# A change to a kernel

A Trainium2 kernel in raw Bass. Each change is traced through the code before it is run; then its result is given, and at the end why.

## The inputs

From the reference program:

~~~python
D_MODEL = 1024
BATCH = 1
SEQ = 256
DEPTH = 2
DEC_BATCH = 1
DEC_SEQ = 256
PAST_LEN = 128
SSD_EXPAND = 2
D_INNER = SSD_EXPAND * D_MODEL
SSD_HEAD_DIM = 64
SSD_HEADS = D_INNER // SSD_HEAD_DIM
SSD_GROUPS = 8
SSD_STATE = 128
SSD_CHUNK = 128
D_CONV = 5
GN = SSD_GROUPS * SSD_STATE
CONV_DIM = D_INNER + 2 * GN
ATTN_HEAD_DIM = 64
HEADS_PER_GROUP = 8
DILATION_GROUPS = ((128, 1), (512, 4), (2048, 16))
ATTN_HEADS = HEADS_PER_GROUP * len(DILATION_GROUPS)
ATTN_WIDTH = ATTN_HEADS * ATTN_HEAD_DIM
ATTN_OUT_WIDTH = HEADS_PER_GROUP * ATTN_HEAD_DIM
REL_BUCKETS = 32
REL_MAX_DISTANCE = 1024
PEER_HEADS = 8
PEER_N_KEYS = 128
PEER_EXPERTS = PEER_N_KEYS * PEER_N_KEYS
PEER_KEY_DIM = 256
PEER_HALF = PEER_KEY_DIM // 2
PEER_TOPK = 16
PEER_TOKEN_BLOCK = 128
RMS_EPS = 1e-6
OFF_XBC = D_INNER
OFF_DT = OFF_XBC + CONV_DIM
OFF_Q = OFF_DT + 2 * SSD_HEADS
OFF_K = OFF_Q + ATTN_WIDTH
OFF_V = OFF_K + ATTN_WIDTH
OFF_GATE = OFF_V + ATTN_WIDTH
_drawn_inputs = setup_inputs
def setup_inputs(seed: int = 0) -> dict:
    key = jax.random.key(seed)
    ks = jax.random.split(key, 24)
    f32 = jnp.float32
    nrm = lambda k, shape, scale: jax.random.normal(k, shape, f32) * scale
    dt0 = jnp.exp(jax.random.uniform(ks[7], (DEPTH, 2, SSD_HEADS), f32, np.log(1e-3), np.log(1e-1)))
    return {
        'x_prompt': nrm(ks[0], (BATCH, SEQ, D_MODEL), 1.0),
        'x_sample': nrm(ks[1], (DEC_BATCH, DEC_SEQ, D_MODEL), 1.0),
        'rel_bias': nrm(ks[2], (REL_BUCKETS, ATTN_HEADS), 0.5),
        'norm1_w': 1.0 + nrm(ks[3], (DEPTH, D_MODEL), 0.05),
        'w_in': nrm(ks[4], (DEPTH, D_MODEL, IN_COLS), D_MODEL ** -0.5),
        'conv_w': nrm(ks[5], (DEPTH, D_CONV, CONV_DIM), D_CONV ** -0.5),
        'conv_b': nrm(ks[6], (DEPTH, CONV_DIM), 0.01),
        'A_log': jnp.log(jax.random.uniform(ks[8], (DEPTH, 2, SSD_HEADS), f32, 1.0, 16.0)),
        'dt_bias': dt0 + jnp.log(-jnp.expm1(-dt0)),
        'D_skip': 1.0 + nrm(ks[9], (DEPTH, SSD_HEADS), 0.1),
        'ssd_norm_w': 1.0 + nrm(ks[10], (DEPTH, D_INNER), 0.05),
        'w_ssd_out': nrm(ks[11], (DEPTH, D_INNER, D_MODEL), D_INNER ** -0.5),
        'w_attn_out': nrm(ks[12], (DEPTH, ATTN_OUT_WIDTH, D_MODEL), ATTN_OUT_WIDTH ** -0.5),
        'w_out': nrm(ks[13], (DEPTH, D_MODEL, D_MODEL), D_MODEL ** -0.5),
        'norm2_w': 1.0 + nrm(ks[14], (DEPTH, D_MODEL), 0.05),
        'w_query': nrm(ks[15], (DEPTH, D_MODEL, PEER_HEADS * PEER_KEY_DIM), D_MODEL ** -0.5),
        'sub_keys': nrm(ks[16], (DEPTH, 2, PEER_N_KEYS, PEER_HALF), PEER_HALF ** -0.5),
        'expert_u': nrm(ks[17], (DEPTH, PEER_EXPERTS, D_MODEL), D_MODEL ** -0.5),
        'expert_v': nrm(ks[18], (DEPTH, PEER_EXPERTS, D_MODEL), PEER_HEADS ** -0.5),
        'final_norm_w': 1.0 + nrm(ks[19], (D_MODEL,), 0.05),
    }
def setup_inputs(seed=0):
    import zlib
    import numpy as np
    out = dict(_drawn_inputs(seed))
    spreads = {}
    factors = {}
    for name, (base, spread) in spreads.items():
        noise = np.random.default_rng([zlib.crc32(name.encode()), seed]).standard_normal(out[name].shape)
        drawn = base * np.exp(spread * noise) if base else spread * noise
        out[name] = __import__('jax').numpy.asarray(drawn.astype(out[name].dtype))
    for name, factor in factors.items():
        out[name] = (out[name] * factor).astype(out[name].dtype)
    return out
~~~

## The kernel

This version passes the check below. Parts that the changes do not touch are left out, as marked.

~~~python
from contextlib import ExitStack
import numpy as np
import concourse.bass as bass
from concourse import mybir
F32 = mybir.dt.float32
BF16 = mybir.dt.bfloat16
U32 = mybir.dt.uint32
U16 = mybir.dt.uint16
ALU = mybir.AluOpType
ACT = mybir.ActivationFunctionType
AX = mybir.AxisListType.X
P = 128
D = 1024
KD = D // P
SEQ = 256
NSEQ = 2
NT = 4
DEPTH = 2
PASSES = DEPTH * NSEQ
D_INNER = 2048
GROUPS = 8
RH = 4
HD = 64
SSD_HEADS = 32
CONV = 5
CONV_DIM = D_INNER + 2 * GROUPS * P
ATTN_WIDTH = 1536
NG = 3
WINDOWS = ((128, 1), (512, 4), (2048, 16))
REL_BUCKETS = 32
REL_MAX = 1024
PH = 8
TOPK = 16
SLOTS_T = PH * TOPK
SLOTS_P = 2 * SLOTS_T
ROWS = 4
COLS = 4
CANDS = ROWS * TOPK + (TOPK - ROWS) * COLS
EXPERTS = 16384
PIECES = 21
EPS = 1e-6
OFF_XBC = D_INNER
OFF_DT = OFF_XBC + CONV_DIM
OFF_Q = OFF_DT + 2 * SSD_HEADS
OFF_K = OFF_Q + ATTN_WIDTH
OFF_V = OFF_K + ATTN_WIDTH
OFF_GATE = OFF_V + ATTN_WIDTH
NEG = -1e30
UNIT = KD * P
RING = 6
UNITS = ([("ssd", g, j) for g in range(GROUPS) for j in range(6)] + [("att", i, j) for i in range(4) for j in range(9)]
         + [("mrg", c, j) for c in range(8) for j in range(5)] + [("out", 0, j) for j in range(8)]
         + [None] * 2 + [("qry", 0, j) for j in range(16)])
SLOT = {u: n % RING for n, u in enumerate(UNITS) if u}
UNITS = [u for u in UNITS if u]
NU = len(UNITS)
ORDER = {u: n for n, u in enumerate(UNITS)}
IN_SLOT = [[u for u in UNITS if SLOT[u] == s] for s in range(RING)]
RUNS = []
# ... lines 60 to 65 left out
RUN_OF = {u: run for run in RUNS for u in run}
FROM_SLOT = [[run for run in RUNS if SLOT[run[0]] == s] for s in range(RING)]
LAG = 3
AHEAD = 6
U_AGAIN = AHEAD + 1
V_AGAIN = AHEAD + LAG + 1
PLACES = U_AGAIN + V_AGAIN
STEP = pow(V_AGAIN, -1, PLACES)
DIAGS = 5
HID = 16
BEHIND = 3.0
REST = PIECES - PH
EACH = {"norm": 20.0, "ssd": 42.5, "att": 57.0, "mrg": 20.0, "out": 31.0, "norm2": 14.0, "query": 4.8, "route": 3.0}
TIMES = {"norm": 1, "ssd": GROUPS, "att": 4, "mrg": 8, "out": 1, "norm2": 1, "query": 2 * PH + 1, "route": REST}
AT = {}
END = 0.0
for phase in EACH:
    AT[phase] = END
    END += EACH[phase] * TIMES[phase]
PARTS = [(0, 0, 0, 4), (0, 0, 4, 8)] + [(m, t, 0, 8) for m in range(PASSES) for t in range(2) if m or t]
PIECES_OF = {4: 8, 8: 10}
def part_of(p, k):
    t, h = k // SLOTS_T, k % SLOTS_T // TOPK
    return next(n for n, (m, tile, lo, hi) in enumerate(PARTS) if (m, tile) == (p, t) and lo <= h < hi)
BESIDE = [("norm", 0, 1, 8, 60), ("ssd", 0, 2, 22, 80), ("ssd", 2, GROUPS, 70, 50), ("att", 0, 4, 65, 15), ("mrg", 0, 8, 42, 5),
          ("out", 0, 1, 11, 0), ("norm2", 0, 1, 5, 100), ("query", 0, 3, 7, 0), ("query", 3, 10, 6, 0), ("query", 10, 2 * PH + 1, 6, 100), ("route", 0, REST, 14, 100)]
LAST_ON_DVE = 3
EARLY = [("query", 14, 17, 3, 100), ("route", 0, REST, 7, 100)]
FEWER = {"ssd": 4, "att": 4, "mrg": 2}
def deal(table):
    return [(AT[phase] + EACH[phase] * (first + (last - first) * (i + 1) / ticks),
             (i + 1) * percent // 100 > i * percent // 100) for phase, first, last, ticks, percent in table for i in range(ticks)]
BESIDE_1 = [(name, lo, hi, n - (FEWER.get(name, 0) if lo != 0 or name != "ssd" else 0), q) for name, lo, hi, n, q in BESIDE]
DEALT = [deal(EARLY), deal(BESIDE_1)] + [deal(BESIDE)] * (PASSES - 2)
assert len(DEALT[0]) + len(DEALT[1]) == len(DEALT[2]) == SLOTS_P
PLAN = [[(0, k, due) for k, (due, _) in enumerate(DEALT[0])],
        [(0, len(DEALT[0]) + k, due) for k, (due, _) in enumerate(DEALT[1])]]
PLAN += [[(m - 1, k, due) for k, (due, _) in enumerate(DEALT[m])] for m in range(2, PASSES)]
ON_PE = [[pe and k < SLOTS_P - LAST_ON_DVE for k, (_, pe) in enumerate(dealt)] for dealt in [DEALT[0] + DEALT[1]] + DEALT[2:]]
EARLY_AT = 12
LATE_PIECES = [(), (0,), (1,), (2,), (), (3,), (4,), (), (5,), (6,), (7,), (), (8,), (9,), (), ()]
LATE_STEPS = 4
LAST_ROUTE = 48
FINALS = {64: (0, 0), 68: (0, 1), 140: (1, 0)}
def place(name, i=0, f=0.0):
    return AT[name] + EACH[name] * (i + f)
def sum_on_pe(p, k):
    if p == PASSES - 1:
        return True
    return ON_PE[p][k]
PE_SLOTS = [[k for k in range(SLOTS_P) if sum_on_pe(p, k)] for p in range(PASSES)]
def pe_sums(p, k):
    return sum(len(PE_SLOTS[q]) for q in range(p)) + sum(1 for s in PE_SLOTS[p] if s <= k)
def dve_sums(p, k):
    return p * SLOTS_P + k + 1 - pe_sums(p, k)
def sums_after(k):
    return list(range(SLOTS_P - LAG - 1, SLOTS_P)) if k == SLOTS_P - 1 else [k - LAG] if k >= LAG else []
PW_N1, PW_N2, PW_CONV = 0, 8, 16
PW_DTB = PW_CONV + GROUPS * 32
PW_ALOG = PW_DTB + 64
PW_KEYS = PW_ALOG + 64
PW_WDT = PW_KEYS + 256
PW = PW_WDT + KD * 64
C_ID, C_LE, C_GE, C_ONE, C_MF, C_MB, C_I16 = 0, 128, 256, 384, 512, 640, 768
CW = C_I16 + 16
RW = 2 * SEQ
BW = SEQ + P
def t5_bucket(rel):
    half = REL_BUCKETS // 2
    exact = half // 2
    n = np.abs(rel)
    large = exact + (np.log(np.maximum(n, 1) / exact) / np.log(REL_MAX / exact) * (half - exact)).astype(np.int32)
    large = np.minimum(large, half - 1)
    return np.where(rel > 0, half, 0) + np.where(n < exact, n, large)
def constants():
    c = np.zeros((P, CW), np.float32)
    i = np.arange(P)
    c[:, C_ID:C_ID + P] = np.eye(P)
    c[:, C_LE:C_LE + P] = i[:, None] <= i[None, :]
    c[:, C_GE:C_GE + P] = i[:, None] >= i[None, :]
    c[:, C_ONE:C_ONE + P] = 1.0
    c[:, C_MF:C_MF + P] = np.where(i[None, :] >= i[:, None], 0.0, NEG)
    c[:, C_MB:C_MB + P] = np.where(i[None, :] <= i[:, None], 0.0, NEG)
    c[:, C_I16:C_I16 + 16] = np.arange(16)
    return c
def bias_constants():
    d = np.arange(RW) - (SEQ - 1)
    hot = (t5_bucket(d)[None, :] == np.arange(REL_BUCKETS)[:, None]).astype(np.float32)
    mask = np.full((NG * 8, RW), NEG, np.float32)
    for g, (win, dil) in enumerate(WINDOWS):
        ok = (d % dil == 0) & (np.abs(d // dil) <= (win // 2) // dil)
        mask[g * 8:(g + 1) * 8, ok] = 0.0
    out = np.zeros((56, RW), np.float32)
    out[0:32] = hot
    out[32:56] = mask
    return out
class Count:
    def __init__(self, sem, per_pass):
        self.sem, self.per_pass = sem, per_pass
    def at(self, m, n):
        return m * self.per_pass + n
def spread(ap, axis, n):
    s = ap.unsqueeze(axis)
    shape = list(s.shape)
    shape[axis] = n
    return s.broadcast_to(shape)
def together(mixer, tick, late=0.0):
    for m in range(PASSES):
        todo = list(PLAN[m])
        for where in mixer(m):
            while todo and todo[0][2] + late <= where:
                tick(*todo.pop(0)[:2])
        while todo:
            tick(*todo.pop(0)[:2])
def build(nc, x_prompt, x_sample, consts, biases, rel, par, w_ssd, w_att, w_mrg, w_out, w_qry, w_uv,
          w_n2, w_final, y_prompt, y_sample):
    with ExitStack() as ctx:
        def sb(name, shape, dt=F32):
            return ctx.enter_context(nc.sbuf_tensor(name, shape, dt))
        def sem(name):
            return ctx.enter_context(nc.semaphore(name))
        def count(name, per_pass):
            return Count(sem(name), per_pass)
        a_dram = nc.dram_tensor("a_rows", [2, SSD_HEADS, SEQ], F32).ap()
        r_dram = nc.dram_tensor("bias_rows", [NG * 8, RW], F32).ap()
        bias_dram = nc.dram_tensor("bias_tiles", [4, P, 6, BW], F32).ap()
        banks = ctx.enter_context(nc.psum_tensor("banks", [P, 6, 512], F32))
        sums = ctx.enter_context(nc.psum_tensor("sums", [P, 2, 512], F32))
        def pb(i, n=512):
            return banks[:, i, 0:n]
        def pb2(i):
            return banks[:, i:i + 2, :].rearrange("p b d -> p (b d)")
        def sum_banks(p, t):
            return banks[:, 0:2, :] if p == PASSES - 1 and t else sums[:, :, :]
        ctx.enter_context(nc.sbuf_tensor("ahead", [P, 32], F32))
# ... lines 201 to 208 left out
        WORDS = 10816
        arena = sb("arena", [P, WORDS])
        pr = sb("pr", [P, PW])
        cst = sb("cst", [P, CW])
        stat = sb("stat", [P, 64])
        idx = sb("idx", [P, 2, SLOTS_T], U32)
        gate = sb("gate", [P, 2, SLOTS_T])
        hid = sb("hid", [P, HID])
        gelu = sb("gelu", [P, HID])
        wgt = sb("wgt", [P, HID])
        diag = [sb(f"diag{n}", [P, P]) for n in range(DIAGS)]
        def row_of(n):
            first = n * STEP % PLACES
            return rows_all[:, first * D:(first + 2) * D]
        late_keys = sb("late_keys", [P, 4 * SLOTS_T])
        iota16 = sb("iota16", [P, 16], BF16)
        ident = cst[:, C_ID:C_ID + P]
        le = cst[:, C_LE:C_LE + P]
        ge = cst[:, C_GE:C_GE + P]
        ones = cst[:, C_ONE:C_ONE + P]
        used = [0]
        def cut(*shape, dt=F32):
            n = 1
            for s in shape:
# ... lines 233 to 248 left out
        first = row_of(AHEAD)
        rel_w, hot_rel, mask_rel, row_rel = first[:, 3 * RW:3 * RW + NG * 8], first[:, 0:RW], first[:, RW:2 * RW], first[:, 2 * RW:3 * RW]
        used[0] = 0
        aBC = cut(2, RH, SEQ)
# ... lines 253 to 255 left out
        E = cut(RH, 6 * P)
        Eb = E.rearrange("p r (k c) -> p r k c", c=P)
# ... lines 258 to 264 left out
        CBs = cut(2 * SEQ)
# ... lines 266 to 273 left out
        def conv_out(g, j):
            return cxa[j] if j < 2 else cxb[g % 2][j - 2]
# ... lines 276 to 283 left out
        BM = cut(6, BW)
# ... lines 285 to 290 left out
            def part(*shape, dt=F32):
                n = 1
                for s in shape:
                    n *= s
                words = n if dt in (F32, U32) else (n + 1) // 2
                v = whole[:, at[0]:at[0] + words]
                at[0] += words
                v = v if dt is F32 else v.bitcast(dt)
                if len(shape) == 1:
                    return v
                names = " ".join(f"d{i}" for i in range(len(shape)))
                return v.rearrange(f"p ({names}) -> p {names}", **{f"d{i}": s for i, s in enumerate(shape)})
# ... lines 303 to 332 left out
        iota_ok, rel_mm, row_ok = sem("iota_ok"), sem("rel_mm"), sem("row_ok")
        par_in = sem("par_in")
        n_ss, n_ms, n_sqrt, n_rs, n_xn, n_xn1, n_tr, hT_ok = (count(n, k) for n, k in (
            ("n_ss", 4), ("n_ms", 2), ("n_sqrt", 2), ("n_rs", 2), ("n_xn", 2), ("n_xn1", 2), ("n_tr", 8), ("hT_ok", 8)))
        dt_mm, dt_ax, dt_u, dt_w, dt_ln, dt_a, dt_c, dt_l, dt_cs, dt_T = (count(n, k) for n, k in (
            ("dt_mm", 1), ("dt_ax", 1), ("dt_u", 2), ("dt_w", 1), ("dt_ln", 1), ("dt_a", 1), ("dt_c", 1), ("dt_l", 1),
            ("dt_cs", 1), ("dt_T", 2)))
        dt_v = count("dt_v", 9)
        aT_out, bc_in = count("aT_out", 16), count("bc_in", 16 * GROUPS)
        masked, ex, added, m_ok = (count(n, k * GROUPS) for n, k in (("masked", 2), ("ex", 4), ("added", 1), ("m_ok", 2)))
        c_acc, c_tap, c_ok, c_s = (count(n, k * GROUPS) for n, k in (("c_acc", 4), ("c_tap", 12), ("c_ok", 4), ("c_s", 4)))
        z_s, cb_mm, cb_ev, xt_mm, xt_ok, y_mm, y_v, y3_ok, sq_ok, y_ok, sq_sum = (count(n, k * GROUPS) for n, k in (
            ("z_s", 1), ("cb_mm", 1), ("cb_ev", 1), ("xt_mm", 1), ("xt_ok", 1), ("y_mm", 1), ("y_v", 2), ("y3_ok", 1),
            ("sq_ok", 1), ("y_ok", 2), ("sq_sum", 1)))
        r_mm, r_ms, r_sq, r_ok = (count(n, 1) for n in ("r_mm", "r_ms", "r_sq", "r_ok"))
        bm_in = count("bm_in", 16 * 4)
        p_ev, vt_mm, vt_ok, s_mm, s_v, s_nm, p_x, p_r, p_f, t_mm, t_ev, o_mm, o_ok = (count(n, 4 * k) for n, k in (
            ("p_ev", 6), ("vt_mm", 1), ("vt_ok", 2), ("s_mm", 4), ("s_v", 4), ("s_nm", 4), ("p_x", 4), ("p_r", 1),
            ("p_f", 4), ("t_mm", 6), ("t_ev", 6), ("o_mm", 1), ("o_ok", 1)))
# ... lines 352 to 362 left out
        def used_up(m, name, i, j):
            return unit.at(m, ORDER[name, i, j] + 1)
        def loaded(e, m, u):
            run = RUN_OF[u]
            s = SLOT[run[0]]
            e.wait_ge(w_in[s], 16 * (m * len(FROM_SLOT[s]) + FROM_SLOT[s].index(run) + 1))
        def ring_of(u):
            return ring_all[:, SLOT[u] * UNIT:(SLOT[u] + 1) * UNIT]
        def summed(e, n):
            p, k = n // SLOTS_P, n % SLOTS_P
            if sum_on_pe(p, k):
                e.wait_ge(v_pe, pe_sums(p, k))
            else:
                e.wait_ge(v_dve, dve_sums(p, k))
        @block.sync
        def _(sp):
            sp.dma_start(cst[:, :], consts).then_inc(cst_in, 16)
            sp.dma_start(x[:, 0:2, :], x_prompt.rearrange("b (t p) d -> p (b t) d", p=P)).then_inc(x_in, 16)
            sp.dma_start(pr[:, :], par[0]).then_inc(par_in, 16)
            sp.dma_start(x[:, 2:4, :], x_sample.rearrange("b (t p) d -> p (b t) d", p=P)).then_inc(x_in1, 16)
            def free(m, u):
                there = IN_SLOT[SLOT[u]]
                n = there.index(u)
                return unit.at(m if n else m - 1, ORDER[there[n - 1]] + 1) if m or n else 0
            def load(m, run):
                name, i, j = run[0]
                l = m // 2
                s = SLOT[run[0]]
                used = max(free(m, u) for u in run)
                if used:
                    sp.wait_ge(unit.sem, used)
                src = {"ssd": lambda: w_ssd[l, i], "att": lambda: w_att[l, i], "mrg": lambda: w_mrg[l, i],
                       "out": lambda: w_out[l], "qry": lambda: w_qry[l]}[name]()
                cols = UNIT * len(run) - (512 if run[-1][0] == "mrg" and run[-1][2] == 4 else 0)
                sp.dma_start(ring_all[:, s * UNIT:s * UNIT + cols], src[:, j * UNIT:j * UNIT + cols]).then_inc(w_in[s], 16)
            for m in range(PASSES):
                for run in RUNS:
# ... lines 400 to 411 left out
        def _(pool):
# ... lines 413 to 415 left out
            for hp in range(4):
                for j in range(2):
                    src = bass.AP(tensor=r_dram.tensor, offset=(2 * hp + j) * RW + P - 1, ap=[[8 * RW, NG], [-1, P], [1, BW]])
                    dst = bias_dram[hp, :, 3 * j:3 * j + 3, :].rearrange("q g k -> g q k")
                    pool.dma_start(dst, src).then_inc(bias_out, 16)
            def mixer(m):
                def decay_rows(g):
                    src = spread(a_dram[:, g * RH:(g + 1) * RH, :].rearrange("d h t -> d (h t)"), 0, P)
                    pool.dma_start(aBC.rearrange("p d h t -> p d (h t)"), src).then_inc(bc_in.sem, 16)
                if m:
                    yield place("ssd", 0, 0.3)
                    late_norm_rows(m - 1)
                yield place("ssd", 0, 0.5)
                pool.wait_ge(dt_T.sem, dt_T.at(m, 2))
                if m:
                    pool.wait_ge(bc_in.sem, bc_in.at(m, 0))
# ... lines 432 to 439 left out
                def bias_tiles(hp):
                    pool.dma_start(BM, bias_dram[hp]).then_inc(bm_in.sem, 16)
# ... lines 442 to 453 left out
            def norm_rows(m, t):
                pool.dma_start(xn2[:, t, :], w_n2[m // 2].partition_broadcast(P)).then_inc(n2_in.sem, 16)
            def late_norm_rows(m):
                if m:
                    pool.wait_ge(u_done, SLOTS_P * m)
                norm_rows(m, 1)
            def gather(n):
                p, k = n // SLOTS_P, n % SLOTS_P
                t, s = k // SLOTS_T, k % SLOTS_T
                if k == 0 or part_of(p, k) != part_of(p, k - 1):
                    pool.wait_ge(i_ok, part_of(p, k) + 1)
                if n >= U_AGAIN:
                    pool.wait_ge(u_done, n - U_AGAIN + 1)
                if n >= V_AGAIN:
                    summed(pool, n - V_AGAIN)
                nc.gpsimd.indirect_dma_start(
                    out=row_of(n), out_offset=None, in_=w_uv,
                    in_offset=bass.IndirectOffsetOnAxis(ap=idx[:, t, s:s + 1], axis=0)).then_inc(g_in[n % V_AGAIN], 16)
            def tick(p, k):
                n = p * SLOTS_P + k
                if n == 0:
                    for first in range(AHEAD):
                        gather(first)
                if n + AHEAD < PASSES * SLOTS_P:
                    gather(n + AHEAD)
# ... lines 479 to 490 left out
            def project(m, name, i, j, out, rhs, start=True, stop=True, k0=0, n=KD):
                w = ring_of((name, i, j))
                loaded(pe, m, (name, i, j))
                for k in range(n):
                    mm = pe.matmul(out, w[:, k * P:(k + 1) * P], rhs[:, k0 + k, :], start=start and k == 0,
                                   stop=stop and k == n - 1)
                mm.then_inc(unit.sem, 1)
            def mixer(m):
                def norm(w):
                    for t in range(2):
                        if t:
                            pe.wait_ge(n_xn1.sem, n_xn1.at(m, w + 1))
                        else:
                            pe.wait_ge(n_xn.sem, n_xn.at(m, w + 1))
                        for half in range(2):
                            for k in range(4):
                                kk = 4 * half + k
                                mm = pe.transpose(pb(2 * t + half)[:, k * P:(k + 1) * P], xn[t][:, kk * P:(kk + 1) * P], ident)
                            mm.then_inc(n_tr.sem, 1)
                    pe.wait_ge(hT_ok.sem, hT_ok.at(m, 4 * w + 4))
# ... lines 511 to 604 left out
                    def scores(qt):
                        if qt == 0:
                            pe.wait_ge(p_ev.sem, p_ev.at(m, 6 * hp + 6))
                        else:
                            pe.wait_ge(s_v.sem, s_v.at(m, 4 * hp + 2))
                        for g in range(NG):
                            for j in range(2):
                                hd = slice(64 * j, 64 * j + 64)
                                mm = pe.matmul(pb2(2 + 2 * j)[:, g * SEQ:(g + 1) * SEQ], qk[2 * g][hd, qt * P:(qt + 1) * P],
                                               qk[2 * g + 1][hd, :], start=True, stop=True)
                                if g == NG - 1:
                                    mm.then_inc(s_mm.sem, 1)
# ... lines 617 to 668 left out
                    def free(o):
                        if o >= 6:
                            cc, i = (o - 6) // 4, (o - 6) % 4
                            if i < 2:
                                pe.wait_ge(sg_ok.sem, sg_ok.at(m, 2 * cc + i + 1))
                            else:
                                pe.wait_ge(m_v.sem, m_v.at(m, 3 * cc + i))
                        elif o % 6 == 4:
                            pe.wait_ge(o_ok.sem, o_ok.at(m, 4))
                        return pb(o % 6, SEQ)
# ... lines 679 to 706 left out
                def key_scores(h):
                    pe.wait_ge(q_ev.sem, q_ev.at(m, 2 * h + 2))
                    if h >= 2:
                        pe.wait_ge(q_sv.sem, q_sv.at(m, h - 1))
                    for t in range(2):
                        for s in range(2):
                            mm = pe.matmul(pb(4 + h % 2)[:, t * 2 * P + s * P:t * 2 * P + (s + 1) * P],
                                           qT[2 * h + s][:, t * P:(t + 1) * P], pr[:, PW_KEYS + s * P:PW_KEYS + (s + 1) * P],
                                           start=True, stop=True)
                    mm.then_inc(q_s.sem, 1)
# ... lines 717 to 744 left out
        def _(act):
# ... lines 746 to 751 left out
            def softmax(n):
                m, t, lo, hi = PARTS[n]
                act.wait_ge(s_d, n + 1)
                act.activation(Ge[:, lo:hi], Ge[:, lo:hi], ACT.Exp).then_inc(s_e, 1)
            def mixer(m):
                l, b = m // 2, m % 2
# ... lines 758 to 776 left out
                act.wait_ge(n_xn.sem, n_xn.at(m, 1))
                act.activation(aexp, pr[:, PW_ALOG:PW_ALOG + 64], ACT.Exp).then_inc(dt_u.sem, 1)
                yield place("norm", 0, 0.92)
                act.wait_ge(dt_ax.sem, dt_ax.at(m, 1))
                act.activation(du, dax, ACT.Exp, scale=-1.0).then_inc(dt_u.sem, 1)
                act.wait_ge(dt_w.sem, dt_w.at(m, 1))
                act.activation(dln, dw, ACT.Ln).then_inc(dt_ln.sem, 1)
                act.wait_ge(dt_c.sem, dt_c.at(m, 1))
                act.activation(lndt, dtc, ACT.Ln).then_inc(dt_l.sem, 1)
                def exps(g, rs):
                    act.wait_ge(masked.sem, masked.at(m, 2 * g + 2))
                    for r in rs:
                        for k, d, si, src in ((1, 0, 0, None), (2, 0, 0, aBC[:, 0, r, P:2 * P]), (5, 0, 1, None),
                                              (3, 1, 1, aBC[:, 1, r, 0:P]), (4, 1, 1, None), (0, 1, 0, None)):
                            col = 32 * d + RH * g + r
                            ins = act.activation(Eb[:, r, k, :], Eb[:, r, k, :] if src is None else src, ACT.Exp,
                                                 bias=bneg[:, si, col:col + 1])
                        ins.then_inc(ex.sem, 1)
                def after_heads(g):
                    act.wait_ge(y3_ok.sem, y3_ok.at(m, g + 1))
                    if g:
                        act.wait_ge(sq_sum.sem, sq_sum.at(m, g))
                    act.activation(sq, y3, ACT.Square).then_inc(sq_ok.sem, 1)
                    if m and g == 4:
                        act.wait_ge(s_v2, 3 * part_of(m - 1, SLOTS_T) + 3)
                    for i in range(2):
                        o = PW_CONV + g * 32 + 8 * (2 + i) + 7
                        act.activation(yT[:, 2 * g + i, :], y3[:, i, :], ACT.Copy, scale=pr[:, o:o + 1]).then_inc(y_ok.sem, 1)
                for g in range(GROUPS):
# ... lines 806 to 831 left out
                    if g:
                        act.wait_ge(m_ok.sem, m_ok.at(m, 2 * g))
                    act.activation(CBs, pb(0), ACT.Copy).then_inc(cb_ev.sem, 1)
                    act.wait_ge(xt_mm.sem, xt_mm.at(m, g + 1))
                    act.activation(xtok, pb(1).rearrange("p (t c) -> p t c", t=2), ACT.Copy).then_inc(xt_ok.sem, 1)
# ... lines 837 to 841 left out
                for hp in range(4):
                    for u in range(6):
                        yield place("att", hp, 0.077 * (u + 1) + 0.01)
                        act.wait_ge(unit.sem, used_up(m, "att", hp, u))
                        if hp == 0 and u == 0:
                            act.wait_ge(ex.sem, ex.at(m, 4 * GROUPS))
                        act.activation(qk[u], pb(u, SEQ), ACT.Copy, scale=HD ** -0.5 if u % 2 == 0 else 1.0).then_inc(p_ev.sem, 1)
                        if hp == 0 and u == 3:
                            yield place("att", 0, 0.37)
# ... lines 851 to 885 left out
                def key_scores(h):
                    act.wait_ge(q_s.sem, q_s.at(m, h + 1))
                    act.activation(sc[:, :, 2 * h * P:(2 * h + 2) * P], pb(4 + h % 2).rearrange("p (t n) -> p t n", t=2),
                                   ACT.Copy).then_inc(q_sv.sem, 1)
# ... lines 890 to 923 left out
            def final(s, t):
                n = 2 * s + t
                act.wait_ge(x_add.sem, x_add.at(PASSES - NSEQ + s, t + 1))
                if n:
                    act.wait_ge(f_v, 2 * n)
                act.activation(fjunk, x[:, n, :], ACT.Square, accum_out=stat[:, 16 + n:17 + n]).then_inc(f_ss, 1)
                act.wait_ge(f_v, 2 * n + 1)
                act.activation(stat[:, 24 + n:25 + n], stat[:, 20 + n:21 + n], ACT.Sqrt).then_inc(f_sq, 1)
# ... lines 932 to 940 left out
        def _(v):
# ... lines 942 to 949 left out
                def step(n, ins):
                    ins.then_inc(k_v, 1)
                def after(n):
                    v.wait_ge(k_v, at + n)
# ... lines 954 to 967 left out
            def search(m, t, h):
                keys = sc.rearrange("p t (h n) -> p t h n", n=P)
                v.wait_ge(q_sv.sem, q_sv.at(m, h + 1))
                best16(steps[0], [keys[:, t, 2 * h + i, :] for i in range(2)], [v16[t][:, h, i, :] for i in range(2)],
                       [x16[t][:, h, i, :] for i in range(2)])
                steps[0] += 7
            def route(n, piece):
                m, t, lo, hi = PARTS[n]
                l, b = m // 2, m % 2
                H = hi - lo
                hs, ks = slice(lo, hi), slice(lo * TOPK, hi * TOPK)
                cand, half, bits, b16, cvh, ci, over, iint = room[t]
                def link(ins):
                    steps[0] += 1
                    ins.then_inc(k_v, 1)
                    v.wait_ge(k_v, steps[0])
# ... lines 984 to 1028 left out
                else:
                    link(v.tensor_scalar(row[t][:, ks], idh[t][:, 0, ks], float(P), float(l * EXPERTS), ALU.mult, ALU.add))
                    v.tensor_tensor(idx[:, t, ks], row[t][:, ks], idh[t][:, 1, ks], ALU.add).then_inc(i_ok, 1)
                    if n:
                        v.wait_ge(s_v2, 3 * n)
                    v.tensor_tensor(Ge[:, hs], cvh[:, hs], spread(cvh[:, hs, 0], 2, TOPK), ALU.subtract).then_inc(s_d, 1)
            def gates(n):
                m, t, lo, hi = PARTS[n]
                hs, ks = slice(lo, hi), slice(lo * TOPK, hi * TOPK)
                v.wait_ge(s_e, n + 1)
                v.tensor_reduce(gsum[:, hs], Ge[:, hs], AX, ALU.add).then_inc(s_v2, 1)
                v.wait_ge(s_v2, 3 * n + 1)
                v.reciprocal(grec[:, hs], gsum[:, hs]).then_inc(s_v2, 1)
                v.wait_ge(s_v2, 3 * n + 2)
                if m:
                    v.wait_ge(g_w, SLOTS_P * (m - 1) + SLOTS_T * (t + 1))
                v.tensor_tensor(gate[:, t, ks].rearrange("p (h k) -> p h k", h=hi - lo), Ge[:, hs],
                                spread(grec[:, hs], 2, TOPK), ALU.mult).then_inc(s_v2, 1)
            def rows_of(m, t, scale):
                v.wait_ge(n2_in.sem, n2_in.at(m, 16 * (t + 1)))
                v.scalar_tensor_tensor(out=xn2[:, t, :], in0=x[:, 2 * (m % 2) + t, :], scalar=scale, in1=xn2[:, t, :],
                                       op0=ALU.mult, op1=ALU.mult).then_inc(xn_ok.sem, 1)
            def late_rows(m):
                v.wait_ge(keep_ok, m + 1)
                rows_of(m, 1, stat[:, 32:33])
            def mixer(m):
                l, b = m // 2, m % 2
                def norm(w, name):
                    yield place(name, 0, 0.2)
                    v.wait_ge(n_ss.sem, n_ss.at(m, 2 * w + 2))
                    v.tensor_scalar(stat[:, 4:6], stat[:, 0:2], 1.0 / D, EPS, ALU.mult, ALU.add).then_inc(n_ms.sem, 1)
                    v.wait_ge(n_sqrt.sem, n_sqrt.at(m, w + 1))
                    v.reciprocal(stat[:, 12:14], stat[:, 8:10]).then_inc(n_rs.sem, 1)
                    v.wait_ge(n_rs.sem, n_rs.at(m, w + 1))
                    v.wait_ge(par_in, 16 * (l + 1))
                    v.tensor_scalar(xn[0], x[:, 2 * b, :], stat[:, 12:13], None, ALU.mult).then_inc(n_xn.sem, 1)
                    yield place(name, 0, 0.62)
                    for n in range(4):
# ... lines 1067 to 1069 left out
                        v.tensor_tensor(hT[:, 4 * half:4 * half + 4, t * P:(t + 1) * P],
                                        pb(n).rearrange("p (k t) -> p k t", k=4),
                                        spread(pr[:, o:o + 4], 2, P), ALU.mult).then_inc(hT_ok.sem, 1)
                if m == 1:
                    v.wait_ge(x_in1, 16)
# ... lines 1075 to 1077 left out
                step = [0]
                def link(ins):
                    step[0] += 1
                    ins.then_inc(dt_v.sem, 1)
                    v.wait_ge(dt_v.sem, dt_v.at(m, step[0]))
                link(v.tensor_tensor(dr0, pb(4, P).rearrange("p (t h) -> p t h", t=2),
                                     spread(pr[:, PW_DTB:PW_DTB + 64], 1, 2), ALU.add))
                v.scalar_tensor_tensor(out=dax, in0=dr0, scalar=-1.0, in1=dr0, op0=ALU.mult, op1=ALU.max).then_inc(dt_ax.sem, 1)
                v.wait_ge(dt_u.sem, dt_u.at(m, 2))
                v.tensor_scalar(dw, du, 1.0, None, ALU.add).then_inc(dt_w.sem, 1)
                v.wait_ge(dt_w.sem, dt_w.at(m, 1))
                link(v.tensor_scalar(dd, dw, -1.0, None, ALU.add))
# ... lines 1090 to 1095 left out
                link(v.tensor_tensor(dd, dd, du, ALU.mult))
                v.scalar_tensor_tensor(out=dtv, in0=dr0, scalar=0.0, in1=dd, op0=ALU.max, op1=ALU.add).then_inc(dt_v.sem, 1)
                v.wait_ge(dt_v.sem, dt_v.at(m, 9))
                v.scalar_tensor_tensor(out=da, in0=dtv, scalar=-1.0, in1=spread(aexp, 1, 2),
                                       op0=ALU.mult, op1=ALU.mult).then_inc(dt_a.sem, 1)
                v.tensor_scalar(dtc, dtv, 1e-37, None, ALU.max).then_inc(dt_c.sem, 1)
                def conv(g, j):
                    v.wait_ge(c_acc.sem, c_acc.at(m, 4 * g + j + 1))
                    for q, k in enumerate((0, 1, 3, 4)):
                        o = k - CONV // 2
                        lo, w = max(0, -o), SEQ - abs(o)
                        acc = conv_out(g, j)[:, lo:lo + w]
                        col = PW_CONV + g * 32 + 8 * j + k
                        ins = v.scalar_tensor_tensor(out=acc, in0=pb(j)[:, lo + o:lo + o + w], scalar=pr[:, col:col + 1], in1=acc,
                                                     op0=ALU.mult, op1=ALU.add)
                        if q < 3:
                            ins.then_inc(c_tap.sem, 1)
                            v.wait_ge(c_tap.sem, c_tap.at(m, 12 * g + 3 * j + q + 1))
                        else:
                            ins.then_inc(c_ok.sem, 1)
                def mask(g):
                    v.wait_ge(bc_in.sem, bc_in.at(m, 16 * (g + 1)))
                    if g:
                        v.wait_ge(y_mm.sem, y_mm.at(m, g))
                    for d, first, c in ((0, 1, C_MF), (1, 0, C_MB)):
                        v.tensor_tensor(Eb[:, :, first:first + 5:4, :], aBC[:, d].rearrange("p r (k c) -> p r k c", c=P),
                                        spread(spread(cst[:, c:c + P], 1, 2), 1, RH), ALU.add).then_inc(masked.sem, 1)
                def weigh(g):
                    v.wait_ge(ex.sem, ex.at(m, 4 * g + 4))
                    own = Eb[:, :, 1:5:3, :]
                    v.tensor_tensor(own, own, Eb[:, :, 0:6:5, :], ALU.add).then_inc(added.sem, 1)
                    v.wait_ge(added.sem, added.at(m, g + 1))
                    v.wait_ge(cb_ev.sem, cb_ev.at(m, g + 1))
                    for q in range(2):
                        both = E[:, 2 * q:2 * q + 2, P:5 * P]
                        v.tensor_tensor(both, both, spread(CBs, 1, 2), ALU.mult).then_inc(m_ok.sem, 1)
                def after_heads(g):
                    v.wait_ge(y_mm.sem, y_mm.at(m, g + 1))
                    if g:
                        v.wait_ge(y_ok.sem, y_ok.at(m, 2 * g))
                    for i in range(2):
                        q = PW_CONV + g * 32 + 8 * (2 + i) + 6
                        v.scalar_tensor_tensor(out=y3[:, i, :], in0=cxb[g % 2][i], scalar=pr[:, q:q + 1],
                                               in1=pb(4)[:, i * SEQ:(i + 1) * SEQ], op0=ALU.mult, op1=ALU.add).then_inc(y_v.sem, 1)
                    v.wait_ge(y_v.sem, y_v.at(m, 2 * g + 2))
                    v.wait_ge(z_s.sem, z_s.at(m, g + 1))
                    v.tensor_tensor(y3, y3, zs[g % 2], ALU.mult).then_inc(y3_ok.sem, 1)
                def squares(g):
                    v.wait_ge(sq_ok.sem, sq_ok.at(m, g + 1))
                    if g:
                        v.wait_ge(sq_sum.sem, sq_sum.at(m, g))
                        v.tensor_tensor(sqsum, sqsum, sq, ALU.add).then_inc(sq_sum.sem, 1)
                    else:
                        v.tensor_copy(sqsum, sq).then_inc(sq_sum.sem, 1)
                for g in range(GROUPS):
# ... lines 1151 to 1156 left out
                    for j in range(4):
# ... lines 1158 to 1164 left out
                        if g == 0 and j == 2:
# ... lines 1166 to 1168 left out
                            v.scalar_tensor_tensor(out=bneg, in0=pb(4, P).rearrange("p (t h) -> p t h", t=2), scalar=-1.0,
                                                   in1=lndt, op0=ALU.mult, op1=ALU.add).then_inc(dt_T.sem, 1)
                            v.tensor_copy(aT[0:64], pb(4)[0:64, 256:512]).then_inc(dt_T.sem, 1)
                    if m and g == LATE_STEPS - 1:
                        yield place("ssd", g, 0.66)
                        gates(part_of(m - 1, SLOTS_T))
                    yield place("ssd", g, 0.95)
                    if g:
                        after_heads(g - 1)
                    mask(g)
                yield place("att", 0, 0.05)
                squares(GROUPS - 2)
                yield place("att", 0, 0.22)
                weigh(GROUPS - 1)
                yield place("att", 0, 0.33)
                after_heads(GROUPS - 1)
                yield place("att", 0, 0.43)
                squares(GROUPS - 1)
                for hp in range(4):
# ... lines 1188 to 1193 left out
                    for c in range(4):
# ... lines 1195 to 1197 left out
                        v.tensor_tensor_reduce(Pm[:, c, :].rearrange("p (g k) -> p g k", g=NG),
                                               pb2(2 + 2 * j)[:, 0:3 * SEQ].rearrange("p (g k) -> p g k", g=NG), near,
                                               1.0, -3e38, ALU.add, ALU.max, mx[:, c:c + 1]).then_inc(s_v.sem, 1)
                        v.wait_ge(s_v.sem, s_v.at(m, 4 * hp + c + 1))
                        v.tensor_scalar(nm[:, c:c + 1], mx[:, c:c + 1], -1.0, None, ALU.mult).then_inc(s_nm.sem, 1)
                        if c == 1:
                            yield place("att", hp, 0.67)
# ... lines 1205 to 1208 left out
                    for c in range(4):
                        v.tensor_scalar(Pm[:, c, :], Pm[:, c, :], rden[:, c:c + 1], None, ALU.mult).then_inc(p_f.sem, 1)
                    if hp == 0:
                        yield place("att", hp, 0.95)
                        v.wait_ge(r_mm.sem, r_mm.at(m, 1))
                        v.tensor_scalar(rstdB[:, :], pb(5, SEQ), 1.0 / D_INNER, EPS, ALU.mult, ALU.add).then_inc(r_ms.sem, 1)
                    if hp == 1:
                        v.wait_ge(r_sq.sem, r_sq.at(m, 1))
                        v.reciprocal(rstdB[:, :], rstdB[:, :]).then_inc(r_ok.sem, 1)
                        v.wait_ge(y_ok.sem, y_ok.at(m, 2 * GROUPS))
                for c in range(8):
# ... lines 1220 to 1223 left out
                    v.wait_ge(r_ok.sem, r_ok.at(m, 1))
                    v.tensor_tensor(sg[c % 2][0], sg[c % 2][0], rstdB[:, :], ALU.mult).then_inc(m_v.sem, 1)
                    v.wait_ge(m_v.sem, m_v.at(m, 3 * c + 1))
                    yield place("mrg", c, 0.9)
                    v.wait_ge(unit.sem, used_up(m, "mrg", c, 3))
                    if c:
                        v.wait_ge(mT_ok.sem, mT_ok.at(m, c))
                    v.tensor_tensor(t1, pb((4 * c + 2) % 6, SEQ), sg[c % 2][0], ALU.mult).then_inc(m_v.sem, 1)
                    yield place("mrg", c, 1.05)
                    v.wait_ge(unit.sem, used_up(m, "mrg", c, 4))
                    v.tensor_tensor(t2, pb((4 * c + 3) % 6, SEQ), sg[c % 2][1], ALU.mult).then_inc(m_v.sem, 1)
                    v.wait_ge(m_v.sem, m_v.at(m, 3 * c + 3))
                    v.tensor_tensor(mT[:, c, :], t1, t2, ALU.add).then_inc(mT_ok.sem, 1)
                yield place("out", 0, 0.98)
                for t in range(2):
# ... lines 1239 to 1242 left out
                    xo = x[:, 2 * b + t, :]
                    v.tensor_tensor(xo, xo, pb2(2 + 2 * t), ALU.add).then_inc(x_mid.sem, 1)
                yield from norm(1, "norm2")
                yield place("norm2", 0, 0.95)
# ... lines 1247 to 1265 left out
            def add_sums(p, t):
                k = SLOTS_T * (t + 1) - 1
                v.wait_ge(v_pe, pe_sums(p, k))
                if dve_sums(p, k):
                    v.wait_ge(v_dve, dve_sums(p, k))
                xo = x[:, 2 * (p % 2) + t, :]
                v.tensor_tensor(xo, xo, sum_banks(p, t).rearrange("p b d -> p (b d)"), ALU.add).then_inc(x_add.sem, 1)
# ... lines 1273 to 1293 left out
            def final(s, t):
                n = 2 * s + t
                v.wait_ge(f_ss, n + 1)
                v.tensor_scalar(stat[:, 20 + n:21 + n], stat[:, 16 + n:17 + n], 1.0 / D, EPS, ALU.mult, ALU.add).then_inc(f_v, 1)
                v.wait_ge(f_sq, n + 1)
                v.reciprocal(stat[:, 28 + n:29 + n], stat[:, 24 + n:25 + n]).then_inc(f_v, 1)
                v.wait_ge(f_v, 2 * n + 2)
                v.wait_ge(f_w, 16)
                if s:
                    v.wait_ge(f_out[t], 16)
                v.scalar_tensor_tensor(out=fin[t], in0=x[:, n, :], scalar=stat[:, 28 + n:29 + n], in1=wfin,
                                       op0=ALU.mult, op1=ALU.mult).then_inc(f_ok, 1)
# ... lines 1306 to 1317 left out
def unit_tiles(w, cols):
    k = w.shape[0] // P
    r = w.reshape(k, P, -1)
    return np.stack([np.ascontiguousarray(r[:, :, c:c + P].transpose(1, 0, 2)).reshape(P, k * P) for c in cols])
def by_partition(w):
    *lead, n, p, cols = w.shape
    return np.moveaxis(w, -3, -2).reshape(*lead, p, n * cols)
# ... lines 1325 to 1332 left out
        w_ssd.append(np.stack([unit_tiles(w, c) for c in cols]))
# ... lines 1334 to 1373 left out
def kernel(**inputs):
# ... lines 1375 to 1379 left out
    for name, a in lay_out({k: _np.asarray(v) for k, v in inputs.items()}).items():
        a = _np.ascontiguousarray(a)
        arrays[f"in_{name}"] = a
        args[name] = nc.dram_tensor(f"in_{name}", a.shape, F32, kind="ExternalInput").ap()
    for name in ("y_prompt", "y_sample"):
        args[name] = nc.dram_tensor(f"out_{name}", (1, SEQ, D), F32, kind="ExternalOutput").ap()
# ... lines 1386 to 1389 left out
~~~

## The check

Each version is built for the chip and then run in the instruction-level simulator with its race detector on. The run must end, and the outputs must be finite and agree with the reference within bounds. A version can fail by a data race, a semaphore race, a deadlock, NaN or inf, wrong values, a read of memory that it has not written, or a refusal by the build. The simulator fills memory that was never written with NaN and refuses most reads of bytes that still belong to an earlier tile. The race detector takes semaphore waits and drains, with what follows from them, as order. Queue order serves between TensorE's matmuls and transposes, except in the row-tile case below; on another engine it does not order a compute instruction's write after an earlier compute instruction's read, whatever the distance. It also counts as data races, when nothing orders them, two engines on one PSUM bank and 32-partition quadrant, reads included; two matmuls from different row tiles of one tiling mode into one bank and quadrant; and two Pool instructions in which different Q7 cores both read or both write the same 16 partitions, the cores being counted from each operand's start partition. A wait on an engine's compute instruction covers its earlier compute instructions. Most reads of SBUF or PSUM bytes last written under another tensor's name are refused, padding included.

## Change 1, to the kernel above

~~~diff
--- before.py
+++ after.py
@@ -46,6 +46,7 @@
 OFF_V = OFF_K + ATTN_WIDTH
 OFF_GATE = OFF_V + ATTN_WIDTH
 NEG = -1e30
+FINITE = 3e38
 UNIT = KD * P
 RING = 6
 UNITS = ([("ssd", g, j) for g in range(GROUPS) for j in range(6)] + [("att", i, j) for i in range(4) for j in range(9)]
@@ -126,7 +127,7 @@
 PW_KEYS = PW_ALOG + 64
 PW_WDT = PW_KEYS + 256
 PW = PW_WDT + KD * 64
-C_ID, C_LE, C_GE, C_ONE, C_MF, C_MB, C_I16 = 0, 128, 256, 384, 512, 640, 768
+C_ID, C_LE, C_GE, C_LE_AGAIN, C_ONE, C_I16 = 0, 128, 256, 384, 512, 640
 CW = C_I16 + 16
 RW = 2 * SEQ
 BW = SEQ + P
@@ -144,8 +145,7 @@
     c[:, C_LE:C_LE + P] = i[:, None] <= i[None, :]
     c[:, C_GE:C_GE + P] = i[:, None] >= i[None, :]
     c[:, C_ONE:C_ONE + P] = 1.0
-    c[:, C_MF:C_MF + P] = np.where(i[None, :] >= i[:, None], 0.0, NEG)
-    c[:, C_MB:C_MB + P] = np.where(i[None, :] <= i[:, None], 0.0, NEG)
+    c[:, C_LE_AGAIN:C_LE_AGAIN + P] = i[:, None] <= i[None, :]
     c[:, C_I16:C_I16 + 16] = np.arange(16)
     return c
 def bias_constants():
@@ -220,6 +220,7 @@
         def row_of(n):
             first = n * STEP % PLACES
             return rows_all[:, first * D:(first + 2) * D]
+        cb_tri = sb("cb_tri", [P, 2, 2, P])
         late_keys = sb("late_keys", [P, 4 * SLOTS_T])
         iota16 = sb("iota16", [P, 16], BF16)
         ident = cst[:, C_ID:C_ID + P]
@@ -339,7 +340,7 @@
             ("dt_cs", 1), ("dt_T", 2)))
         dt_v = count("dt_v", 9)
         aT_out, bc_in = count("aT_out", 16), count("bc_in", 16 * GROUPS)
-        masked, ex, added, m_ok = (count(n, k * GROUPS) for n, k in (("masked", 2), ("ex", 4), ("added", 1), ("m_ok", 2)))
+        tri_ok, ex, scaled, m_ok = (count(n, k * GROUPS) for n, k in (("tri_ok", 2), ("ex", 4), ("scaled", 2), ("m_ok", 2)))
         c_acc, c_tap, c_ok, c_s = (count(n, k * GROUPS) for n, k in (("c_acc", 4), ("c_tap", 12), ("c_ok", 4), ("c_s", 4)))
         z_s, cb_mm, cb_ev, xt_mm, xt_ok, y_mm, y_v, y3_ok, sq_ok, y_ok, sq_sum = (count(n, k * GROUPS) for n, k in (
             ("z_s", 1), ("cb_mm", 1), ("cb_ev", 1), ("xt_mm", 1), ("xt_ok", 1), ("y_mm", 1), ("y_v", 2), ("y3_ok", 1),
@@ -784,12 +785,16 @@
                 act.wait_ge(dt_c.sem, dt_c.at(m, 1))
                 act.activation(lndt, dtc, ACT.Ln).then_inc(dt_l.sem, 1)
                 def exps(g, rs):
-                    act.wait_ge(masked.sem, masked.at(m, 2 * g + 2))
+                    act.wait_ge(bc_in.sem, bc_in.at(m, 16 * (g + 1)))
+                    if g:
+                        act.wait_ge(y_mm.sem, y_mm.at(m, g))
+                    else:
+                        act.wait_ge(dt_T.sem, dt_T.at(m, 2))
                     for r in rs:
-                        for k, d, si, src in ((1, 0, 0, None), (2, 0, 0, aBC[:, 0, r, P:2 * P]), (5, 0, 1, None),
-                                              (3, 1, 1, aBC[:, 1, r, 0:P]), (4, 1, 1, None), (0, 1, 0, None)):
+                        for k, n, d, si in ((1, 2, 0, 0), (3, 2, 1, 1), (5, 1, 0, 1), (0, 1, 1, 0)):
                             col = 32 * d + RH * g + r
-                            ins = act.activation(Eb[:, r, k, :], Eb[:, r, k, :] if src is None else src, ACT.Exp,
+                            t = P if k == 5 else 0
+                            ins = act.activation(E[:, r, k * P:(k + n) * P], aBC[:, d, r, t:t + n * P], ACT.Exp,
                                                  bias=bneg[:, si, col:col + 1])
                         ins.then_inc(ex.sem, 1)
                 def after_heads(g):
@@ -1113,22 +1118,24 @@
                             v.wait_ge(c_tap.sem, c_tap.at(m, 12 * g + 3 * j + q + 1))
                         else:
                             ins.then_inc(c_ok.sem, 1)
-                def mask(g):
-                    v.wait_ge(bc_in.sem, bc_in.at(m, 16 * (g + 1)))
-                    if g:
-                        v.wait_ge(y_mm.sem, y_mm.at(m, g))
-                    for d, first, c in ((0, 1, C_MF), (1, 0, C_MB)):
-                        v.tensor_tensor(Eb[:, :, first:first + 5:4, :], aBC[:, d].rearrange("p r (k c) -> p r k c", c=P),
-                                        spread(spread(cst[:, c:c + P], 1, 2), 1, RH), ALU.add).then_inc(masked.sem, 1)
                 def weigh(g):
+                    v.wait_ge(cb_ev.sem, cb_ev.at(m, g + 1))
+                    on_diag = CBs.rearrange("p (b c) -> p b c", c=P)[:, 0:4:3, :]
+                    for n, c in enumerate((C_LE, C_GE)):
+                        v.tensor_tensor(cb_tri[:, n], on_diag, cst[:, c:c + 2 * P].rearrange("p (b c) -> p b c", c=P),
+                                        ALU.mult).then_inc(tri_ok.sem, 1)
                     v.wait_ge(ex.sem, ex.at(m, 4 * g + 4))
-                    own = Eb[:, :, 1:5:3, :]
-                    v.tensor_tensor(own, own, Eb[:, :, 0:6:5, :], ALU.add).then_inc(added.sem, 1)
-                    v.wait_ge(added.sem, added.at(m, g + 1))
-                    v.wait_ge(cb_ev.sem, cb_ev.at(m, g + 1))
-                    for q in range(2):
-                        both = E[:, 2 * q:2 * q + 2, P:5 * P]
-                        v.tensor_tensor(both, both, spread(CBs, 1, 2), ALU.mult).then_inc(m_ok.sem, 1)
+                    own, other = Eb[:, :, 1:5:3, :], Eb[:, :, 0:6:5, :]
+                    for n, blocks in enumerate(((1, 4), (0, 5))):
+                        v.wait_ge(tri_ok.sem, tri_ok.at(m, 2 * g + n + 1))
+                        for i, k in enumerate(blocks):
+                            ins = v.scalar_tensor_tensor(out=Eb[:, :, k, :], in0=Eb[:, :, k, :], scalar=FINITE,
+                                                         in1=spread(cb_tri[:, n, i], 1, RH), op0=ALU.min, op1=ALU.mult)
+                        ins.then_inc(scaled.sem, 1)
+                    across = E[:, :, 2 * P:4 * P]
+                    v.tensor_tensor(across, across, spread(CBs[:, P:3 * P], 1, RH), ALU.mult).then_inc(m_ok.sem, 1)
+                    v.wait_ge(scaled.sem, scaled.at(m, 2 * g + 2))
+                    v.tensor_tensor(own, own, other, ALU.add).then_inc(m_ok.sem, 1)
                 def after_heads(g):
                     v.wait_ge(y_mm.sem, y_mm.at(m, g + 1))
                     if g:
@@ -1175,7 +1182,6 @@
                     yield place("ssd", g, 0.95)
                     if g:
                         after_heads(g - 1)
-                    mask(g)
                 yield place("att", 0, 0.05)
                 squares(GROUPS - 2)
                 yield place("att", 0, 0.22)
~~~

### Trace

1. The hunks in order.
 - `FINITE = 3e38`: a Python constant.
 - Constant table: `C_MF`, `C_MB` go; `C_LE_AGAIN` = 384, `C_ONE` = 512, `C_I16` = 640; `CW` drops from 784 to 656 words.
 - `constants()`: the two NEG masks are replaced by a second LE triangle.
 - `cb_tri = sb("cb_tri", [P, 2, 2, P])`: new SBUF, 2,048 bytes per partition.
 - Semaphores: `masked`, `added` go; `tri_ok` and `scaled` come, 2 per group each; `ex` (4) and `m_ok` (2) stay.
 - ScalarE `exps`: waits on `bc_in` and `y_mm` or `dt_T`; four activations per head in place of six, all reading `aBC`.
 - VectorE `mask` removed, `weigh` rewritten.
 - The call `mask(g)` removed from the group loop.

2. Constant layout. `CW` = 640 + 16 = 656, and `C_I16` fills 640 to 655. `cst[:, c:c + 2 * P]` with c = 128 gives LE then GE; with c = 256 it gives 256 to 511, GE then LE again. `ones` follows the symbol `C_ONE`. `cst` is loaded whole from `consts`. The old `mask` already read `cst` on VectorE, and the new reads follow the transposes with `ident`, whose results VectorE waits for. Those bytes are written in time.

3. Do the exponentials fill the same six blocks? Formerly blocks 1 and 5 took `aBC[:,0]` halves 0 and 1, blocks 0 and 4 took `aBC[:,1]` halves 0 and 1, block 2 was d=0 half 1, block 3 was d=1 half 0. Now (1,2,0,0) writes E columns 128 to 383 from d=0 columns 0 to 255: blocks 1 and 2, si 0. (3,2,1,1) writes blocks 3 and 4 from d=1, si 1. (5,1,0,1) has t = 128: block 5, d=0 half 1, si 1. (0,1,1,0) is block 0, d=1 half 0, si 0. Sources and bias columns all match, and each head ends with one `ex` increment, four per group.

4. Is the triangle right for each block? The old MF (column >= row) is LE and went on blocks 1 and 5; MB is GE, on 0 and 4. `on_diag` takes CB blocks 0 and 3. `cb_tri[:, 0]` = (CB0·LE, CB3·GE), applied to blocks (1, 4): LE on 1, GE on 4. `cb_tri[:, 1]` = (CB0·GE, CB3·LE), applied to (0, 5): GE on 0, LE on 5. `across` covers blocks 2 and 3 with CB blocks 1 and 2, `CBs[:, P:3P]`. Finally 1 += 0 and 4 += 5. Formerly (E1+E0)·CB0, now E1·CB0·LE + E0·CB0·GE: equal.

5. Can the unmasked exponentials spoil the result? With A up to 16 and softplus steps of some tenths, 128 steps can pass exponent 88, so ScalarE can write +inf in the wrong triangle of blocks 0, 1, 4, 5. The next reader is `op0=ALU.min` with 3e38, which is below the fp32 maximum, so inf becomes 3e38, and times an exact zero of `cb_tri` it is ±0. On the kept triangle the decay exponent is non-positive apart from the ln dt bias, so the clamp never bites. Blocks 2 and 3 have no clamp, but there every target lies on the decaying side. The inf exists only in E, between the activation and the min. No check of finiteness on an intermediate is stated, only on outputs, so no NaN arises here.

6. Ordering on VectorE inside `weigh`, g = 0. The Trainium skill's Vector page says the pipeline drain does not make a same-engine read-after-write safe, so each link needs a wait. Triangle products bring `tri_ok` to 1 and 2; the loop waits 1, then 2, before reading `cb_tri[:, 0]` and `[:, 1]`. The second instruction of each pair increments `scaled`, to 1 and 2; `own + other` waits for 2, which covers all four. For g = 7 the values within a pass are 15 and 16 for both; per pass 16, as the counters declare.

7. `cb_tri` is single-buffered: does `weigh(1)` overwrite what `weigh(0)` still reads? The write after read would be unordered by queue alone, but `v.wait_ge(scaled.sem, scaled.at(m, 2 * g + 2))` already stands in `weigh(0)` after the last reader. Closed, also across passes.

8. E between engines. VectorE waits for `ex` 4g+4 before touching E and for `cb_ev` g+1 before CBs. ScalarE waits `y_mm` g before overwriting E for group g, so the matmuls of group g-1 are done. CBs is overwritten after `m_ok` 2g; its last reader is `across`, an earlier instruction than the second `m_ok` increment.

9. The removed waits. `masked` also ordered `bneg` and everything earlier on VectorE before ScalarE. For g = 0, `act.wait_ge(dt_T.sem, dt_T.at(m, 2))` supplies `bneg` and all VectorE work of the previous pass; later groups follow on the same queue after that wait. `aBC` is now read by ScalarE alone, and `ex` covers those reads. The Pool wait before reloading `aBC` is left out; since `exps` already read `aBC`, it had to cover ScalarE before, and a mention of `masked` would be an undefined name. Late routing between `dt_T` and the old `mask(0)` uses rooms whose placement is left out; it continues through g = 3 while E is in use.

10. Does `bc_in` remain a sound count on ScalarE? One DMA per group adds 16, and the wait is for 16(g+1). The value is the one VectorE used to await. Nothing new increments it.

11. Deadlock? ScalarE's `exps(g)` needs `y_mm` g, which needs `weigh(g-1)` through `m_ok`; formerly the same chain ran through `mask(g)`. `weigh` waits `cb_ev` before `ex` rather than after; both come from ScalarE without needing `weigh(g)`. No cycle appears.

12. What does `m_ok` now promise? Formerly increment 1 meant heads 0 and 1 complete, increment 2 heads 2 and 3. Now increment 1 means blocks 2 and 3 of all heads, and increment 2 the diagonal sums. A TensorE consumer waiting for 2g+1 to start heads 0 and 1 would read blocks 1 and 4 while `own` is being written: a data race. A consumer waiting for 2g+2 is safe. The TensorE `heads` lines are left out, so this cannot be settled; the printed ScalarE consumer waits for the full pair.

13. Operands. `scalar_tensor_tensor` takes [P, 4, 128] for out, in0 and the broadcast in1, fp32, all in SBUF from partition 0, so start quadrants agree. Step-3 and step-5 block slices have two elements each. Net SBUF growth is 2,048 − 512 = 1,536 bytes; the total cannot be formed.

14. Weighing. Algebra, masks, clamp and printed waits close. The riskiest new access is the in-place diagonal sum before TensorE reads it, closed only for a consumer awaiting both `m_ok` increments; the closest printed line is `v.wait_ge(scaled.sem, scaled.at(m, 2 * g + 2))`, which orders the sum itself. Space and a per-half wait in `heads` are the remaining doubts. The forecast is a pass, with a data race as the likeliest alternative.

Verdict before the run: it passes the check (chance of passing: 66 in 100).

### Result

The version produced NaN or inf.

~~~text
NonfiniteError: dt.float32@arena_set+1280:[[10816, 128], [1, 256]]_acted has 1384 nonfinite elements, 4.2236328125%
~~~

## Trying a fix

The message names an activation output in `arena`: rows of 10816 words (`WORDS`), 128 partitions, 256 columns; 1384 of 32768 elements is 4.2236 percent. The new `exps` writes 256 columns for `(1, 2, 0, 0)` and `(3, 2, 1, 1)`, so one of these is the likely writer; left-out cuts hide the base of offset 1280. With `mask` gone, `aBC` plus `bneg` is positive in the dropped triangle, passes 88 and gives inf. The check looks at the instruction's own output, before `ALU.min` in `weigh`. Step 5 wrongly trusted that later clamp. The bound must precede `Exp`; here it is put on the sum, since one half of `aBC` serves two biases; VectorE can add and cap all six blocks. Block sums also return to head pairs, the former meaning of `m_ok`, for likely half-wise consumers.

~~~diff
--- before.py
+++ after.py
@@ -341,5 +341,5 @@
         dt_v = count("dt_v", 9)
         aT_out, bc_in = count("aT_out", 16), count("bc_in", 16 * GROUPS)
-        tri_ok, ex, scaled, m_ok = (count(n, k * GROUPS) for n, k in (("tri_ok", 2), ("ex", 4), ("scaled", 2), ("m_ok", 2)))
+        tri_ok, ex, scaled, m_ok = (count(n, k * GROUPS) for n, k in (("tri_ok", 4), ("ex", 4), ("scaled", 2), ("m_ok", 2)))
         c_acc, c_tap, c_ok, c_s = (count(n, k * GROUPS) for n, k in (("c_acc", 4), ("c_tap", 12), ("c_ok", 4), ("c_s", 4)))
         z_s, cb_mm, cb_ev, xt_mm, xt_ok, y_mm, y_v, y3_ok, sq_ok, y_ok, sq_sum = (count(n, k * GROUPS) for n, k in (
@@ -786,16 +786,7 @@
                 act.activation(lndt, dtc, ACT.Ln).then_inc(dt_l.sem, 1)
                 def exps(g, rs):
-                    act.wait_ge(bc_in.sem, bc_in.at(m, 16 * (g + 1)))
-                    if g:
-                        act.wait_ge(y_mm.sem, y_mm.at(m, g))
-                    else:
-                        act.wait_ge(dt_T.sem, dt_T.at(m, 2))
+                    act.wait_ge(tri_ok.sem, tri_ok.at(m, 4 * g + 2))
                     for r in rs:
-                        for k, n, d, si in ((1, 2, 0, 0), (3, 2, 1, 1), (5, 1, 0, 1), (0, 1, 1, 0)):
-                            col = 32 * d + RH * g + r
-                            t = P if k == 5 else 0
-                            ins = act.activation(E[:, r, k * P:(k + n) * P], aBC[:, d, r, t:t + n * P], ACT.Exp,
-                                                 bias=bneg[:, si, col:col + 1])
-                        ins.then_inc(ex.sem, 1)
+                        act.activation(E[:, r, :], E[:, r, :], ACT.Exp).then_inc(ex.sem, 1)
                 def after_heads(g):
                     act.wait_ge(y3_ok.sem, y3_ok.at(m, g + 1))
@@ -1119,4 +1110,18 @@
                         else:
                             ins.then_inc(c_ok.sem, 1)
+                def exponents(g):
+                    v.wait_ge(bc_in.sem, bc_in.at(m, 16 * (g + 1)))
+                    if g:
+                        v.wait_ge(y_mm.sem, y_mm.at(m, g))
+                    else:
+                        v.wait_ge(dt_T.sem, dt_T.at(m, 2))
+                    for k, n, d, si in ((1, 2, 0, 0), (3, 2, 1, 1), (5, 1, 0, 1), (0, 1, 1, 0)):
+                        col = 32 * d + RH * g
+                        t = P if k == 5 else 0
+                        ins = v.tensor_tensor(E[:, :, k * P:(k + n) * P], aBC[:, d, :, t:t + n * P],
+                                              spread(bneg[:, si, col:col + RH], 2, n * P), ALU.add)
+                    ins.then_inc(tri_ok.sem, 1)
+                    v.wait_ge(tri_ok.sem, tri_ok.at(m, 4 * g + 1))
+                    v.tensor_scalar(E, E, 80.0, None, ALU.min).then_inc(tri_ok.sem, 1)
                 def weigh(g):
                     v.wait_ge(cb_ev.sem, cb_ev.at(m, g + 1))
@@ -1126,7 +1131,6 @@
                                         ALU.mult).then_inc(tri_ok.sem, 1)
                     v.wait_ge(ex.sem, ex.at(m, 4 * g + 4))
-                    own, other = Eb[:, :, 1:5:3, :], Eb[:, :, 0:6:5, :]
                     for n, blocks in enumerate(((1, 4), (0, 5))):
-                        v.wait_ge(tri_ok.sem, tri_ok.at(m, 2 * g + n + 1))
+                        v.wait_ge(tri_ok.sem, tri_ok.at(m, 4 * g + n + 3))
                         for i, k in enumerate(blocks):
                             ins = v.scalar_tensor_tensor(out=Eb[:, :, k, :], in0=Eb[:, :, k, :], scalar=FINITE,
@@ -1134,7 +1138,9 @@
                         ins.then_inc(scaled.sem, 1)
                     across = E[:, :, 2 * P:4 * P]
-                    v.tensor_tensor(across, across, spread(CBs[:, P:3 * P], 1, RH), ALU.mult).then_inc(m_ok.sem, 1)
+                    v.tensor_tensor(across, across, spread(CBs[:, P:3 * P], 1, RH), ALU.mult)
                     v.wait_ge(scaled.sem, scaled.at(m, 2 * g + 2))
-                    v.tensor_tensor(own, own, other, ALU.add).then_inc(m_ok.sem, 1)
+                    for q in range(2):
+                        own = Eb[:, 2 * q:2 * q + 2, 1:5:3, :]
+                        v.tensor_tensor(own, own, Eb[:, 2 * q:2 * q + 2, 0:6:5, :], ALU.add).then_inc(m_ok.sem, 1)
                 def after_heads(g):
                     v.wait_ge(y_mm.sem, y_mm.at(m, g + 1))
@@ -1183,4 +1189,5 @@
                     if g:
                         after_heads(g - 1)
+                    exponents(g)
                 yield place("att", 0, 0.05)
                 squares(GROUPS - 2)
~~~

`Exp` now sees at most 80, so its output is finite, while kept exponents stay far below the cap and dropped ones still meet an exact zero. `tri_ok` has four increments per group: sums, cap and two triangle products. No SBUF or semaphore is added. VectorE now also writes blocks 2 and 3 early, so arena overlap is one risk; left-out waits on `aBC` and the half-wise `m_ok` consumer are others. A pass is likelier than not. Chance of passing: 80 in 100.

The patched version passed the check.

The pass confirms that capping the sum before Exp removes the inf; it proves neither the separate hunk on `m_ok`, a guess at left-out `heads` lines, nor anything on a chip, where nothing ran. The fault is cured, but ScalarE waits for VectorE again and no longer reads `aBC`. `FINITE` is now superfluous. The address is the input, not E: after `used[0] = 0` comes `aBC`, and word 1280 is `aBC[:, 1, 1, :]`, so (3, 2, 1, 1).

## Why change 1 failed

The run shows the rule: the simulator checks an activation's own result, so a later `ALU.min` cannot excuse an inf. Before the change, `mask(g)` added -1e30 in the wrong triangle before Exp, which gave 0 there.

By the code, min would turn inf into 3e38 and a triangle zero would make it 0, so likely only the checker objects. The chip's Exp above overflow and its min on inf are not run.

The trace in hindsight. Step 5 went wrong. It saw that "ScalarE can write +inf in the wrong triangle" and then closed on "No check of finiteness on an intermediate is stated, only on outputs". The check lists "NaN or inf" among the failures without limiting it to outputs, beside its demand that the outputs be finite, so the step had no ground to treat a non-finite intermediate as allowed.

Step 14 repeated the error by counting the clamp among the things that close. Step 12's possible race was left open; no run shows it. In the patched version each `m_ok` increment again completes two whole heads, so that doubt does not arise there.

To carry over. When a mask applied before Exp is replaced by a clamp and a zero multiply after it, work out the largest exponent Exp now receives; this simulator refused the inf in the activation's own output, whatever a later instruction does with it.
